# Two-layer HGRN2 and gMLP trunk with squared-ReLU MLPs

A Trainium2 kernel in Tile, and a series of changes to it. Each change is traced through the code, then its result is given.

The kernel keeps the residual stream feature-major in the eight `hT` tiles, and token-major in `ht` for the last MLP, and runs 173 weight blocks, listed in `specs`, against the activations in `S1` and `S2`. For each block, DMAs on the Sync queue fill `raw` tiles; `split_weights` then writes a rounded float32r high half with ScalarE and the remainder with VectorE into `wt` tiles, and TensorE adds the high-by-high and cross products in PSUM, mostly in one two-bank tile per block. `take` hands out the tiles of one block after `prefetch` has traced those of the next, so loading and splitting overlap the matmuls. VectorE and ScalarE evacuate PSUM and, with GpSimd and TensorE, do the norms, the gated recurrence in chunks of 64, the spatial mixing and the MLP activations. Tile derives every semaphore from the tile accesses, and pools with a fixed slot count per tag bound how far the loads run ahead.

## The reference

~~~python
import jax, jax.numpy as jnp
from jax import lax
import numpy as np
D_MODEL = 2048
BATCH = 1
SEQ = 256
DEPTH = 2
CHUNK = 64
N_MIXERS = 2
N_HGRN_LAYERS = (DEPTH + 1) // 2
N_GMLP_LAYERS = DEPTH // 2
HGRN_EXPAND = 128
HGRN_HEADS = D_MODEL // HGRN_EXPAND
FORGET_DIM = HGRN_HEADS * HGRN_EXPAND
HGRN_HEAD_V = D_MODEL // HGRN_HEADS
HGRN_IN_WIDTH = 2 * FORGET_DIM + 2 * D_MODEL
GMLP_BLOCK = 128
GMLP_HALF = D_MODEL
GMLP_GROUPS = 16
GMLP_GROUP_DIM = GMLP_HALF // GMLP_GROUPS
D_FF = 4 * D_MODEL
NORM_EPS = 1e-6
kernel_name = "hgrn2_gmlp_interleaved_trunk"
def rms_norm(x, gain):
    xf = x.astype(jnp.float32)
    y = xf * lax.rsqrt(jnp.mean(xf * xf, axis=-1, keepdims=True) + NORM_EPS)
    return (y * gain.astype(jnp.float32)).astype(x.dtype)
def layer_norm(x, gain, bias):
    xf = x.astype(jnp.float32)
    mu = jnp.mean(xf, axis=-1, keepdims=True)
    xc = xf - mu
    y = xc * lax.rsqrt(jnp.mean(xc * xc, axis=-1, keepdims=True) + NORM_EPS)
    return (y * gain.astype(jnp.float32) + bias.astype(jnp.float32)).astype(x.dtype)
def hgrn2_mixer(h, w_in, w_out, g_norm, lb):
    B, S, _ = h.shape
    proj = h @ w_in
    q, f, i, g = jnp.split(proj, [FORGET_DIM, 2 * FORGET_DIM, 2 * FORGET_DIM + D_MODEL], axis=-1)
    q = jax.nn.silu(q.astype(jnp.float32))
    forget = lb + (1.0 - lb) * jax.nn.sigmoid(f.astype(jnp.float32))
    k = 1.0 - forget
    log_f = jnp.log(forget)
    v = i.astype(jnp.float32)
    nc = S // CHUNK
    def to_chunks(t, d):
        return t.reshape(B, nc, CHUNK, HGRN_HEADS, d).transpose(1, 0, 3, 2, 4)
    qc = to_chunks(q, HGRN_EXPAND)
    kc = to_chunks(k, HGRN_EXPAND)
    gc = to_chunks(log_f, HGRN_EXPAND)
    vc = to_chunks(v, HGRN_HEAD_V)
    causal = jnp.tril(jnp.ones((CHUNK, CHUNK), dtype=bool))
    def step(state, inp):
        q_t, k_t, g_t, v_t = inp
        b = jnp.cumsum(g_t, axis=2)
        o_inter = jnp.einsum('bhtd,bhde->bhte', q_t * jnp.exp(b), state)
        rel = b[:, :, :, None, :] - b[:, :, None, :, :]
        decay = jnp.exp(jnp.where(causal[:, :, None], rel, -jnp.inf))
        scores = jnp.einsum('bhtd,bhtsd,bhsd->bhts', q_t, decay, k_t)
        o = o_inter + jnp.einsum('bhts,bhse->bhte', scores, v_t)
        b_last = b[:, :, -1:, :]
        new_state = (jnp.exp(b_last[:, :, 0, :])[..., None] * state
                     + jnp.einsum('bhsd,bhse->bhde', k_t * jnp.exp(b_last - b), v_t))
        return new_state, o
    state0 = jnp.zeros((B, HGRN_HEADS, HGRN_EXPAND, HGRN_HEAD_V), jnp.float32)
    _, o = lax.scan(step, state0, (qc, kc, gc, vc))
    o = o.transpose(1, 0, 3, 2, 4).reshape(B, S, HGRN_HEADS, HGRN_HEAD_V)
    o = o * lax.rsqrt(jnp.mean(o * o, axis=-1, keepdims=True) + NORM_EPS) * g_norm.astype(jnp.float32)
    gate = jax.nn.silu(g.astype(jnp.float32)).reshape(B, S, HGRN_HEADS, HGRN_HEAD_V)
    o = (o * gate).reshape(B, S, D_MODEL).astype(h.dtype)
    return o @ w_out
def gmlp_mixer(h, w_in, w_out, ln_gain, ln_bias, w_spatial, b_spatial):
    B, S, _ = h.shape
    z = jax.nn.gelu(h @ w_in, approximate=False)
    u, v = jnp.split(z, 2, axis=-1)
    v = layer_norm(v, ln_gain, ln_bias)
    nb = S // GMLP_BLOCK
    v = v.reshape(B, nb, GMLP_BLOCK, GMLP_GROUPS, GMLP_GROUP_DIM)
    chunk_id = jnp.arange(GMLP_BLOCK) // CHUNK
    mask = chunk_id[None, :] <= chunk_id[:, None]
    w = jnp.where(mask[None], w_spatial, 0)
    mixed = jnp.einsum('gts,bnsgc->bntgc', w, v) + b_spatial.T[None, None, :, :, None]
    out = u * mixed.reshape(B, S, GMLP_HALF)
    return out @ w_out
def sq_relu_mlp(h, w1, w2):
    a = jax.nn.relu(h @ w1)
    return (a * a) @ w2
def setup_inputs(seed: int = 0) -> dict:
    key = jax.random.key(seed)
    ks = jax.random.split(key, 16)
    f32 = jnp.float32
    nrm = lambda k, shape, scale: jax.random.normal(k, shape, f32) * scale
    return {
        "x": nrm(ks[0], (BATCH, SEQ, D_MODEL), 1.0),
        "norm_mix": 1.0 + nrm(ks[1], (DEPTH, D_MODEL), 0.05),
        "norm_mlp": 1.0 + nrm(ks[2], (DEPTH, D_MODEL), 0.05),
        "final_norm": 1.0 + nrm(ks[3], (D_MODEL,), 0.05),
        "hgrn_w_in": nrm(ks[4], (N_HGRN_LAYERS, D_MODEL, HGRN_IN_WIDTH), D_MODEL ** -0.5),
        "hgrn_w_out": nrm(ks[5], (N_HGRN_LAYERS, D_MODEL, D_MODEL), D_MODEL ** -0.5),
        "hgrn_g_norm": 1.0 + nrm(ks[6], (N_HGRN_LAYERS, HGRN_HEAD_V), 0.05),
        "hgrn_lb_logits": nrm(ks[7], (DEPTH + 1, FORGET_DIM), 0.5),
        "gmlp_w_in": nrm(ks[8], (N_GMLP_LAYERS, D_MODEL, 2 * GMLP_HALF), D_MODEL ** -0.5),
        "gmlp_w_out": nrm(ks[9], (N_GMLP_LAYERS, GMLP_HALF, D_MODEL), GMLP_HALF ** -0.5),
        "gmlp_ln_gain": 1.0 + nrm(ks[10], (N_GMLP_LAYERS, GMLP_HALF), 0.05),
        "gmlp_ln_bias": nrm(ks[11], (N_GMLP_LAYERS, GMLP_HALF), 0.02),
        "gmlp_w_spatial": nrm(ks[12], (N_GMLP_LAYERS, GMLP_GROUPS, GMLP_BLOCK, GMLP_BLOCK), GMLP_BLOCK ** -0.5),
        "gmlp_b_spatial": 1.0 + nrm(ks[13], (N_GMLP_LAYERS, GMLP_GROUPS, GMLP_BLOCK), 0.1),
        "mlp_w1": nrm(ks[14], (DEPTH, D_MODEL, D_FF), D_MODEL ** -0.5),
        "mlp_w2": nrm(ks[15], (DEPTH, D_FF, D_MODEL), D_FF ** -0.5),
    }
def reference(x, norm_mix, norm_mlp, final_norm, hgrn_w_in, hgrn_w_out, hgrn_g_norm,
              hgrn_lb_logits, gmlp_w_in, gmlp_w_out, gmlp_ln_gain, gmlp_ln_bias,
              gmlp_w_spatial, gmlp_b_spatial, mlp_w1, mlp_w2):
    lb_table = jnp.cumsum(jax.nn.softmax(hgrn_lb_logits.astype(jnp.float32), axis=0), axis=0)
    h = x
    for i in range(DEPTH):
        j = i // N_MIXERS
        hn = rms_norm(h, norm_mix[i])
        if i % N_MIXERS == 0:
            mix = hgrn2_mixer(hn, hgrn_w_in[j], hgrn_w_out[j], hgrn_g_norm[j], lb_table[i])
        else:
            mix = gmlp_mixer(hn, gmlp_w_in[j], gmlp_w_out[j], gmlp_ln_gain[j], gmlp_ln_bias[j],
                             gmlp_w_spatial[j], gmlp_b_spatial[j])
        h = h + mix.astype(h.dtype)
        h = h + sq_relu_mlp(rms_norm(h, norm_mlp[i]), mlp_w1[i], mlp_w2[i]).astype(h.dtype)
    return rms_norm(h, final_norm)
_drawn_inputs = setup_inputs
def setup_inputs(seed=0):
    import zlib
    import numpy as np
    out = dict(_drawn_inputs(seed))
    spreads = {}
    factors = {'gmlp_ln_gain': 3.694, 'gmlp_ln_bias': 8.0}
    for name, (base, spread) in spreads.items():
        noise = np.random.default_rng([zlib.crc32(name.encode()), seed]).standard_normal(out[name].shape)
        drawn = base * np.exp(spread * noise) if base else spread * noise
        out[name] = __import__('jax').numpy.asarray(drawn.astype(out[name].dtype))
    for name, factor in factors.items():
        out[name] = (out[name] * factor).astype(out[name].dtype)
    return out
~~~

## The kernel

This version passes the check below.

~~~python
from contextlib import ExitStack, nullcontext
import concourse.bass as bass
import concourse.tile as tile
from concourse import mybir
from concourse._compat import with_exitstack
from concourse.masks import make_identity
F32 = mybir.dt.float32
FR = mybir.dt.float32r
U8 = mybir.dt.uint8
AF = mybir.ActivationFunctionType
ALU = mybir.AluOpType
PSUM = bass.MemoryType.PSUM
P = 128
T = 256
D = 2048
KT = D // P
NP = KT // 2
FF = 8192
EPS = 1e-6
ECAP = 2.0e9
WARM = 7
PRIO_EV = 100
PRIO = 50
def f32(ap):
    return ap.bitcast(F32)
@with_exitstack
def trunk(ctx: ExitStack, tc: tile.TileContext, x, norm_mix, norm_mlp, final_norm, hgrn_w_in, hgrn_w_out,
          hgrn_g_norm, hgrn_lb_logits, gmlp_w_in, gmlp_w_out, gmlp_ln_gain, gmlp_ln_bias, gmlp_w_spatial,
          gmlp_b_spatial, mlp_w1, mlp_w2, level_masks, out):
    nc = tc.nc
    V, S, G, M = nc.vector, nc.scalar, nc.gpsimd, nc.tensor
    cp = ctx.enter_context(tc.tile_pool(name="cp", bufs=1))
    rawp = ctx.enter_context(tc.tile_pool(name="rawp", bufs=3))
    wtp = ctx.enter_context(tc.tile_pool(name="wtp", bufs=5))
    evp = ctx.enter_context(tc.tile_pool(name="evp", bufs=2))
    psw = ctx.enter_context(tc.tile_pool(name="psw", bufs=2, space=PSUM))
    pss = ctx.enter_context(tc.tile_pool(name="pss", bufs=4, space=PSUM))
    def bank(name):
        return pss.tile([P, 512], F32, tag="ps", name=name)
    ident = cp.tile([P, P], F32, name="ident")
    make_identity(nc, ident)
    ones = cp.tile([P, P], F32, name="ones")
    G.memset(ones, 1.0)
    onesr = cp.tile([P, P], FR, name="onesr")
    V.tensor_copy(onesr, ones)
    epsc = cp.tile([P, 1], F32, name="epsc")
    G.memset(epsc, EPS)
    mhalf = cp.tile([P, 4], F32, name="mhalf")
    G.memset(mhalf, -0.5)
    mone = cp.tile([P, 4], F32, name="mone")
    G.memset(mone, -1.0)
    hT = [cp.tile([P, 2, T], F32, name=f"hT{i}") for i in range(NP)]
    S1 = [cp.tile([P, 2, 512], FR, name=f"s1_{i}") for i in range(NP)]
    S2 = [cp.tile([P, 2, 512], FR, name=f"s2_{i}") for i in range(NP)]
    specs = []
    def add(w, r0, cols, width=256):
        for c in cols:
            specs.append((w, r0, c * width, width))
    for hp in range(NP):
        for s in (1, 0, 2, 3):
            specs.append((hgrn_w_in[0], 0, s * D + hp * 256, 256))
    add(hgrn_w_out[0], 0, range(8))
    for g in range(4):
        add(mlp_w1[0], 0, range(g * 8, g * 8 + 8))
        add(mlp_w2[0], g * D, range(8))
    add(gmlp_w_in[0], 0, range(4, 8), 512)
    add(gmlp_w_in[0], 0, range(8))
    add(gmlp_w_out[0], 0, range(8))
    for g in range(4):
        add(mlp_w1[1], 0, range(g * 8, g * 8 + 8))
        if g < 3:
            add(mlp_w2[1], g * D, range(4), 512)
        else:
            add(mlp_w2[1], g * D, range(3), 512)
            add(mlp_w2[1], g * D, range(6, 8))
    ready = {}
    state = {"load": 0, "use": 0}
    def load_part(n, raw, k0, k1):
        w, r0, c0, width = specs[n]
        kr = 2048 // width
        nc.sync.dma_start(
            out=raw[:, k0 % kr:k0 % kr + k1 - k0, :],
            in_=w[r0 + k0 * P:r0 + k1 * P, c0:c0 + width].rearrange("(k p) n -> p k n", p=P))
    def raw_tile(n, c):
        raw = rawp.tile([P, 2048], F32, tag="raw", name=f"raw{n}_{c}")
        return raw.rearrange("p (k n) -> p k n", n=specs[n][3])
    def split_weights(n, raw, q, parts=1):
        width = specs[n][3]
        kw = 1024 // width
        wt = wtp.tile([P, 2048], FR, tag="wt", name=f"wt{n}_{q}").rearrange("p (k n) -> p k n", k=kw)
        src = raw[:, kw * (q % 2):kw * (q % 2) + kw, :]
        with tc.high_priority(offset=PRIO if n > 1 else 0):
            for i in range(parts):
                kk = slice(i * kw // parts, (i + 1) * kw // parts)
                S.copy(wt[:, kk, 0:width], src[:, kk, :])
                V.tensor_tensor(wt[:, kk, width:2 * width], src[:, kk, :], f32(wt[:, kk, 0:width]), op=ALU.subtract)
        ready.setdefault(n, []).append(wt)
    def prefetch():
        n = state["load"]
        if n >= len(specs):
            return
        state["load"] = n + 1
        kr = 2048 // specs[n][3]
        for c in range(KT // kr):
            raw = raw_tile(n, c)
            load_part(n, raw, kr * c, kr * c + kr)
            for q in range(2):
                split_weights(n, raw, 2 * c + q)
    def take():
        n = state["use"]
        state["use"] = n + 1
        while state["load"] <= n + 1 and state["load"] < len(specs):
            prefetch()
        return ready.pop(n), psw.tile([P, 2, 512], F32, tag="pw", name=f"pw{n}")
    def mm_feat(pt, wts, xs, ks=range(KT)):
        for k in ks:
            wt = wts[k // 4][:, k % 4, :]
            xk = xs[k // 2][:, k % 2, :]
            for n in range(2):
                M.matmul(pt[:, n, :], lhsT=wt[:, n * P:(n + 1) * P], rhs=xk, start=(k == 0), stop=False)
                M.matmul(pt[:, n, 256:512], lhsT=wt[:, 256 + n * P:256 + (n + 1) * P], rhs=xk[:, 0:256],
                         start=False, stop=(k == KT - 1))
    def mm_tok(pt, wts, xs):
        for k in range(KT):
            wt = wts[k // 4][:, k % 4, :]
            xk = xs[k // 2][:, k % 2, :]
            for n in range(2):
                pn = pt[:, n, :]
                M.matmul(pn, lhsT=xk[:, n * P:(n + 1) * P], rhs=wt, start=(k == 0), stop=False)
                M.matmul(pn[:, 256:512], lhsT=xk[:, 256 + n * P:256 + (n + 1) * P], rhs=wt[:, 0:256],
                         start=False, stop=(k == KT - 1))
    def mm_wide(pt, wts, xs):
        for k in range(KT):
            wt = wts[k // 2][:, k % 2, :]
            xk = xs[k // 2][:, k % 2, :]
            for n in range(2):
                hi, lo = xk[:, n * P:(n + 1) * P], xk[:, 256 + n * P:256 + (n + 1) * P]
                M.matmul(pt[:, n, :], lhsT=hi, rhs=wt[:, 0:512], start=(k == 0), stop=False)
                M.matmul(pt[:, n, :], lhsT=hi, rhs=wt[:, 512:1024], start=False, stop=False)
                M.matmul(pt[:, n, :], lhsT=lo, rhs=wt[:, 0:512], start=False, stop=(k == KT - 1))
    def evac(pt, name, dst=None, tag="z", R=None):
        tb = evp.tile([P, 2, T], F32, tag="tb", name=f"tb_{name}")
        if dst is None:
            dst = evp.tile([P, 2, T], F32, tag=tag, name=f"z_{name}")
        with tc.high_priority(offset=PRIO_EV):
            S.copy(tb, pt[:, :, 256:512])
            V.tensor_tensor(dst, pt[:, :, 0:256], tb, op=ALU.add)
        if R is not None:
            V.tensor_tensor(dst, dst, R.unsqueeze(1).to_broadcast([P, 2, T]), op=ALU.mult)
        return dst
    def evac_tok(pt, name, dst, col):
        tb = evp.tile([P, 2, T], F32, tag="tb", name=f"tb_{name}")
        for j in range(2):
            with tc.high_priority(offset=PRIO_EV):
                S.activation(tb[:, j, :], pt[:, j, 256:512], AF.Copy, scale=col[:, j:j + 1])
                V.scalar_tensor_tensor(dst[:, j, :], pt[:, j, 0:256], col[:, j:j + 1], tb[:, j, :],
                                       op0=ALU.mult, op1=ALU.add)
    def split(dst, src):
        S.copy(dst[:, :, 0:256], src)
        V.tensor_tensor(dst[:, :, 256:512], src, f32(dst[:, :, 0:256]), op=ALU.subtract)
    def gained(dst, src, col):
        tg = late2.tile([P, 2, T], F32, tag="a", name="tg")
        for j in range(2):
            G.tensor_scalar(tg[:, j, :], src[:, j, :], col[:, j:j + 1], None, op0=ALU.mult)
        split(dst, tg)
    masks = cp.tile([P, 5, P], U8, name="masks")
    rows0 = cp.tile([32, P], F32, name="rows0")
    rows = cp.tile([81, P], F32, name="rows")
    cols0 = cp.tile([P, 32], F32, name="cols0")
    cols = cp.tile([P, 81], F32, name="cols")
    if WARM:
        wps = bank("wps")
        for i in range(WARM):
            M.matmul(wps[:, 0:P], lhsT=ones, rhs=ones, start=True, stop=True)
    warm = cp.tile([P, 1], F32, name="warm")
    S.activation(warm, epsc, AF.Exp)
    R0 = cp.tile([P, T], F32, name="R0")
    r0c = cp.tile([P, 2], F32, name="r0c")
    with tc.tile_pool(name="x0", bufs=1) as x0, tc.tile_pool(name="x1", bufs=2) as x1:
        xt = [x0.tile([P, 2, 512], F32, name=f"xt{c}") for c in range(4)]
        ssp = x0.tile([P, 2, 4], F32, name="ssp")
        nc.scalar.dma_start(out=rows0, in_=norm_mix.rearrange("l (k p) -> (l k) p", p=P))
        raws = [[raw_tile(0, 0), raw_tile(0, 1)],
                [raw_tile(1, 0), x0.tile([P, 8, 256], F32, name="raw1_1")]]
        for c in range(4):
            for h in range(2 if c == 0 else 1):
                w = 256 if c == 0 else 512
                nc.sync.dma_start(out=xt[c][:, :, h * w:(h + 1) * w],
                                  in_=x[0, :, c * 512 + h * w:c * 512 + (h + 1) * w].rearrange("(a p) d -> p a d", p=P))
                if c == 0:
                    load_part(0, raws[0][0], 2 * h, 2 * h + 2)
            for n in range(2):
                if n or c:
                    load_part(n, raws[n][c // 2], 4 * c, 4 * c + 4)
        pw = [psw.tile([P, 2, 512], F32, tag="pw", name=f"pw{n}") for n in range(2)]
        pc = bank("pc0")
        M.transpose(pc[:, 0:32], rows0, ident[0:32, 0:32])
        V.tensor_copy(cols0, pc[:, 0:32])
        for c in range(4):
            for i in (2 * c, 2 * c + 1):
                pt = bank(f"xT{i}")
                for k in range(2):
                    o = (2 * i + k) % 4
                    for j in range(2):
                        M.transpose(pt[:, k * T + j * P:k * T + (j + 1) * P], xt[c][:, j, o * P:(o + 1) * P], ident)
                for k in range(2):
                    g = cols0[:, 2 * i + k:2 * i + k + 1]
                    ptk = pt[:, k * T:(k + 1) * T]
                    S.activation(S1[i][:, k, 0:256], ptk, AF.Copy, scale=g)
                    V.scalar_tensor_tensor(S1[i][:, k, 256:512], ptk, g, f32(S1[i][:, k, 0:256]),
                                           op0=ALU.mult, op1=ALU.subtract)
                if i % 2:
                    S.copy(hT[i].rearrange("p a t -> p (a t)"), pt)
                else:
                    V.tensor_copy(hT[i].rearrange("p a t -> p (a t)"), pt)
            for n in range(2):
                split_weights(n, raws[n][c // 2], c, parts=1 if c or n else 2)
                mm_feat(pw[n], ready[n], S1, range(4 * c, 4 * c + 4))
        state["load"] = state["use"] = 2
        nc.sync.dma_start(out=rows[0:32, :], in_=norm_mlp.rearrange("l (k p) -> (l k) p", p=P))
        nc.sync.dma_start(out=rows[32:80, :], in_=hgrn_lb_logits.rearrange("l (k p) -> (l k) p", p=P))
        nc.sync.dma_start(out=rows[80:81, :], in_=hgrn_g_norm)
        mf32 = x0.tile([P, 5, P], F32, name="mf32")
        nc.sync.dma_start(out=mf32, in_=level_masks.rearrange("l p t -> p l t"))
        G.tensor_copy(masks, mf32)
        pc = bank("pc")
        M.transpose(pc[:, 0:81], rows, ident[0:81, 0:81])
        V.tensor_copy(cols, pc[:, 0:81])
        for c in range(4):
            for j in range(2):
                junk = x1.tile([P, 512], F32, tag="junk", name=f"junk{c}{j}")
                if j:
                    V.scalar_tensor_tensor(junk, xt[c][:, j, :], 1.0, xt[c][:, j, :], op0=ALU.mult, op1=ALU.mult,
                                           accum_out=ssp[:, j, c:c + 1])
                else:
                    S.activation(junk, xt[c][:, j, :], AF.Square, accum_out=ssp[:, j, c:c + 1])
        s2 = x0.tile([P, 2, 2], F32, name="s2")
        V.tensor_tensor(s2, ssp[:, :, 0:2], ssp[:, :, 2:4], op=ALU.add)
        ms = x0.tile([P, 2], F32, name="ms")
        V.tensor_tensor(ms, s2[:, :, 0], s2[:, :, 1], op=ALU.add)
        V.tensor_scalar(ms, ms, 1.0 / D, EPS, op0=ALU.mult, op1=ALU.add)
        G.tensor_tensor(r0c, ms, mhalf[:, 0:2], op=ALU.pow)
    def spread(R, col, name):
        pq = bank(f"pb_{name}")
        for j in range(2):
            dg = evp.tile([P, P], F32, tag="dg", name=f"dg_{name}{j}")
            V.tensor_scalar(dg, ident, col[:, j:j + 1], None, op0=ALU.mult)
            M.matmul(pq[:, j * P:(j + 1) * P], lhsT=ones, rhs=dg, start=True, stop=True)
        S.copy(R, pq[:, 0:T])
    lbw = cp.tile([P, 6, KT], F32, name="lbw")
    lg = cols[:, 32:80].rearrange("p (l h) -> p l h", l=3)
    V.tensor_tensor(lbw[:, 0, :], lg[:, 0, :], lg[:, 1, :], op=ALU.max)
    V.tensor_tensor(lbw[:, 0, :], lbw[:, 0, :], lg[:, 2, :], op=ALU.max)
    for l in range(3):
        V.tensor_tensor(lbw[:, 1 + l, :], lg[:, l, :], lbw[:, 0, :], op=ALU.subtract)
    S.activation(lbw[:, 1:4, :], lbw[:, 1:4, :], AF.Exp)
    V.tensor_tensor(lbw[:, 4, :], lbw[:, 1, :], lbw[:, 2, :], op=ALU.add)
    V.tensor_tensor(lbw[:, 4, :], lbw[:, 4, :], lbw[:, 3, :], op=ALU.add)
    V.reciprocal(lbw[:, 5, :], lbw[:, 4, :])
    lb = cp.tile([P, KT], F32, name="lb")
    V.tensor_tensor(lb, lbw[:, 1, :], lbw[:, 5, :], op=ALU.mult)
    a4 = cp.tile([P, KT], F32, name="a4")
    V.tensor_scalar(a4, lb, -0.25, 0.25, op0=ALU.mult, op1=ALU.add)
    ma4 = cp.tile([P, KT], F32, name="ma4")
    V.tensor_scalar(ma4, a4, -1.0, None, op0=ALU.mult)
    gn2 = cp.tile([P, 1], F32, name="gn2")
    V.tensor_scalar(gn2, cols[:, 80:81], 0.5, None, op0=ALU.mult)
    with tc.tile_pool(name="hg", bufs=1) as hg, tc.tile_pool(name="hg2", bufs=2) as hg2:
        reset = hg.tile([P, 8, 64], F32, name="reset")
        G.memset(reset, 1.0)
        G.memset(reset[:, :, 0:1], 0.0)
        Pm = [hg.tile([P, 2, 3, P], F32, name=f"Pm{i}") for i in range(2)]
        for t in Pm:
            G.memset(t, 0.0)
        def wide(pool, tag, name):
            return pool.tile([P, 2, T], F32, tag=tag, name=f"{tag}_{name}")
        def flat(t):
            return t.rearrange("p a t -> p (a t)")
        for hp in range(NP):
            h0 = 2 * hp
            if hp:
                wts, pt = take()
                mm_feat(pt, wts, S1)
            else:
                pt = pw[0]
                prefetch()
                spread(R0, r0c, "a")
            zf = evac(pt, f"f{hp}", R=R0)
            e = wide(hg, "e", hp)
            S.activation(e, zf, AF.Exp, scale=-1.0)
            V.tensor_scalar(flat(e), flat(e), ECAP, None, op0=ALU.min)
            thf = wide(hg, "thf", hp)
            S.activation(thf, zf, AF.Tanh, scale=0.5)
            l1 = wide(hg, "l1", hp)
            l2 = wide(hg, "gx", f"l2_{hp}")
            with tc.high_priority(offset=PRIO_EV):
                for j in range(2):
                    S.activation(l1[:, j, :], e[:, j, :], AF.Ln, scale=lb[:, h0 + j:h0 + j + 1], bias=1.0)
                ln = S.activation(l2, e, AF.Ln, bias=1.0)
            if hp:
                pending(ln)
            V.tensor_tensor(l1, l1, l2, op=ALU.subtract)
            c = wide(hg, "c", hp)
            V.tensor_tensor_scan(flat(c), reset.rearrange("p a b -> p (a b)"), flat(l1), 0.0,
                                 op0=ALU.mult, op1=ALU.add)
            k = wide(hg, "k", hp)
            for j in range(2):
                V.tensor_scalar(k[:, j, :], thf[:, j, :], ma4[:, h0 + j:h0 + j + 1], a4[:, h0 + j:h0 + j + 1],
                                op0=ALU.mult, op1=ALU.add)
            if hp:
                wts, pt = take()
                mm_feat(pt, wts, S1)
            else:
                pt = pw[1]
            zq = evac(pt, f"q{hp}", R=R0)
            thq = wide(hg, "thf", f"q{hp}")
            S.activation(thq, zq, AF.Tanh, scale=0.5)
            q = wide(hg, "q", hp)
            V.scalar_tensor_tensor(flat(q), flat(thq), 1.0, flat(zq), op0=ALU.add, op1=ALU.mult)
            Gs = []
            for h in (32, 16, 8):
                dl = wide(hg2, "dl", f"{hp}_{h}")
                cv = flat(c).rearrange("p (b j i) -> p b j i", j=2, i=h)
                dv = flat(dl).rearrange("p (b j i) -> p b j i", j=2, i=h)
                nb = 256 // h
                ref = cv[:, :, 0, h - 1:h].to_broadcast([P, nb, h])
                V.tensor_tensor(dv[:, :, 0, :], ref, cv[:, :, 0, :], op=ALU.subtract)
                V.tensor_tensor(dv[:, :, 1, :], cv[:, :, 1, :], ref, op=ALU.subtract)
                S.activation(dl, dl, AF.Exp)
                gl = wide(hg2, "gl", f"{hp}_{h}")
                gv = flat(gl).rearrange("p (b j i) -> p b j i", j=2, i=h)
                for j, src in ((0, k), (1, q)):
                    sv = flat(src).rearrange("p (b j i) -> p b j i", j=2, i=h)
                    V.tensor_tensor(gv[:, :, j, :], dv[:, :, j, :], sv[:, :, j, :], op=ALU.mult)
                Gs.append((gl, gl))
            dd = wide(hg2, "dl", f"{hp}_d")
            cv = flat(c).rearrange("p (b i) -> p b i", i=8)
            V.tensor_tensor(flat(dd).rearrange("p (b i) -> p b i", i=8), cv,
                            cv[:, :, 3:4].to_broadcast([P, 64, 8]), op=ALU.subtract)
            qd = wide(hg, "qd", hp)
            kd = wide(hg, "kd", hp)
            S.activation(qd, dd, AF.Exp)
            S.activation(kd, dd, AF.Exp, scale=-1.0)
            V.tensor_tensor(qd, qd, q, op=ALU.mult)
            V.tensor_tensor(kd, kd, k, op=ALU.mult)
            Gs.append((kd, qd))
            de = wide(hg2, "dl", f"{hp}_e")
            c8 = flat(c).rearrange("p (b i) -> p b i", i=64)
            V.tensor_tensor(flat(de).rearrange("p (b i) -> p b i", i=64), c8[:, :, 63:64].to_broadcast([P, 8, 64]),
                            c8, op=ALU.subtract)
            ek = wide(hg, "l1", f"ek{hp}")
            S.activation(ek, de, AF.Exp)
            eq = wide(hg, "e", f"eq{hp}")
            S.activation(eq, c, AF.Exp)
            def ch(t):
                return t.rearrange("p a (m i) -> p a m i", i=64)
            g64 = wide(hg, "g64", hp)
            V.tensor_tensor(ch(g64)[:, :, 0::2, :], ch(ek)[:, :, 0::2, :], ch(k)[:, :, 0::2, :], op=ALU.mult)
            V.tensor_tensor(ch(g64)[:, :, 1::2, :], ch(eq)[:, :, 1::2, :], ch(q)[:, :, 1::2, :], op=ALU.mult)
            Gs.append((g64, g64))
            gx = wide(hg, "gx", hp)
            V.tensor_tensor(ch(gx)[:, :, 0::3, :], ch(g64)[:, :, 0::3, :],
                            ch(eq)[:, :, 1:3, 63:64].to_broadcast([P, 2, 2, 64]), op=ALU.mult)
            V.tensor_tensor(ch(gx)[:, :, 1, :], ch(ek)[:, :, 1, :], ch(k)[:, :, 1, :], op=ALU.mult)
            V.tensor_tensor(ch(gx)[:, :, 2, :], ch(eq)[:, :, 2, :], ch(q)[:, :, 2, :], op=ALU.mult)
            pm = Pm[hp % 2]
            for li, (kl, ql) in enumerate(Gs):
                sc = bank(f"sc{hp}_{li}")
                scv = sc.rearrange("p (a b t) -> p a b t", a=2, b=2)
                for j in range(2):
                    for b in range(2):
                        M.matmul(scv[:, j, b, :], lhsT=kl[:, j, b * P:(b + 1) * P], rhs=ql[:, j, b * P:(b + 1) * P],
                                 start=True, stop=True)
                V.copy_predicated(pm[:, :, 0::2, :],
                                  masks[:, li:li + 1, :].unsqueeze(1).to_broadcast([P, 2, 2, P]), scv)
            sx = bank(f"sx{hp}")
            sxv = sx.rearrange("p (a t) -> p a t", a=4)
            for j in range(2):
                M.matmul(sxv[:, j, :], lhsT=gx[:, j, 0:P], rhs=gx[:, j, P:T], start=True, stop=True)
            S.copy(pm[:, :, 1, :], sxv[:, 0:2, :])
            wts, pt = take()
            mm_tok(pt, wts, S1)
            v = wide(hg2, "v", hp)
            evac_tok(pt, f"i{hp}", v, r0c)
            po = bank(f"po{hp}")
            pov = po.rearrange("p (a t) -> p a t", a=2)
            for j in range(2):
                M.matmul(pov[:, j, :], lhsT=v[:, 0, j * P:(j + 1) * P], rhs=pm[:, j, 0:2, :], start=True, stop=False)
                M.matmul(pov[:, j, P:T], lhsT=v[:, 1, j * P:(j + 1) * P], rhs=pm[:, j, 2, :], start=False, stop=True)
            o2 = wide(hg, "e", f"o2_{hp}")
            S.activation(o2, pov, AF.Square)
            pn = bank(f"pn{hp}")
            o2s = hg.tile([P, 2, 512], FR, tag="o2s", name=f"o2s{hp}")
            S.copy(o2s[:, 0, :], flat(o2))
            V.tensor_tensor(o2s[:, 1, :], flat(o2), f32(o2s[:, 0, :]), op=ALU.subtract)
            for j in range(2):
                M.matmul(pn, lhsT=onesr, rhs=o2s[:, j, :], start=(j == 0), stop=(j == 1))
            wts, pt = take()
            mm_feat(pt, wts, S1)
            zg = evac(pt, f"g{hp}", R=R0)
            sg = wide(hg, "sg", hp)
            S.activation(sg, zg, AF.Tanh, scale=0.5)
            V.scalar_tensor_tensor(flat(sg), flat(sg), 1.0, flat(zg), op0=ALU.add, op1=ALU.mult)
            def norm(ln=None, hp=hp, po=po, pn=pn, sg=sg):
                rs = wide(hg, "qd", f"rs{hp}")
                with tc.issue_after(ln.ins) if ln is not None else nullcontext(), tc.high_priority(offset=PRIO_EV):
                    S.activation(flat(rs), pn, AF.Ln, scale=1.0 / P, bias=epsc)
                S.activation(rs, rs, AF.Exp, scale=-0.5)
                on = wide(hg, "kd", f"on{hp}")
                V.scalar_tensor_tensor(flat(on), po, gn2, flat(rs), op0=ALU.mult, op1=ALU.mult)
                V.tensor_tensor(on, on, sg, op=ALU.mult)
                split(S2[hp], on)
            pending = norm
        pending()
    late = ctx.enter_context(tc.tile_pool(name="late", bufs=1))
    late2 = ctx.enter_context(tc.tile_pool(name="late2", bufs=2))
    class Stats:
        def __init__(self, name):
            self.name = name
            self.acc = late.tile([P, 2, T], F32, tag="ssacc", name=f"ss_{name}")
        def put(self, i):
            if i == 0:
                S.activation(self.acc, hT[0], AF.Square)
            else:
                sq = late2.tile([P, 2, T], F32, tag="a", name=f"sq_{self.name}{i}")
                S.activation(sq, hT[i], AF.Square)
                G.tensor_tensor(self.acc, self.acc, sq, op=ALU.add)
        def column(self, power):
            tot = late.tile([P, T], F32, tag="sstot", name=f"tot_{self.name}")
            G.tensor_tensor(tot, self.acc[:, 0, :], self.acc[:, 1, :], op=ALU.add)
            pq = bank(f"pq_{self.name}")
            for j in range(2):
                M.matmul(pq[:, j:j + 1], lhsT=tot[:, j * P:(j + 1) * P], rhs=ones[:, 0:1], start=True, stop=True)
            m = late.tile([P, 2], F32, name=f"m_{self.name}")
            V.tensor_scalar(m, pq[:, 0:2], 1.0 / D, EPS, op0=ALU.mult, op1=ALU.add)
            col = late.tile([P, 2], F32, name=f"col_{self.name}")
            G.tensor_tensor(col, m, power[:, 0:2], op=ALU.pow)
            return col
    def out_proj(stats, gain0):
        for i in range(NP):
            wts, pt = take()
            mm_feat(pt, wts, S2)
            y = evac(pt, f"op{i}")
            V.tensor_tensor(hT[i], hT[i], y, op=ALU.add)
            stats.put(i)
            gained(S1[i], hT[i], cols[:, gain0 + 2 * i:gain0 + 2 * i + 2])
    def ff_in():
        for i in range(NP):
            wts, pt = take()
            mm_feat(pt, wts, S1)
            z = evac(pt, f"ff{i}")
            a = late2.tile([P, 2, T], F32, tag="a", name=f"a{i}")
            V.scalar_tensor_tensor(a.rearrange("p a t -> p (a t)"), z.rearrange("p a t -> p (a t)"), 0.0,
                                   z.rearrange("p a t -> p (a t)"), op0=ALU.max, op1=ALU.mult)
            split(S2[i], a)
    st = Stats("c")
    out_proj(st, 0)
    st_c = st
    R2 = late.tile([P, T], F32, name="R2")
    st = Stats("d")
    ym = tc.tile_pool(name="ym", bufs=1)
    yacc = ym.__enter__().tile([P, NP, 2, T], F32, name="yacc")
    for g in range(4):
        ff_in()
        if g == 0:
            spread(R2, st_c.column(mone), "c")
        for i in range(NP):
            wts, pt = take()
            mm_feat(pt, wts, S2)
            if g == 0:
                evac(pt, f"w2_{g}_{i}", dst=yacc[:, i])
            else:
                y = evac(pt, f"w2_{g}_{i}")
                V.tensor_tensor(yacc[:, i], yacc[:, i], y, op=ALU.add)
            if g == 3:
                y2 = late2.tile([P, 2, T], F32, tag="a", name=f"y2_{i}")
                V.tensor_tensor(y2, yacc[:, i], R2.unsqueeze(1).to_broadcast([P, 2, T]), op=ALU.mult)
                V.tensor_tensor(hT[i], hT[i], y2, op=ALU.add)
                st.put(i)
                gained(S1[i], hT[i], cols0[:, 16 + 2 * i:16 + 2 * i + 2])
    ym.__exit__(None, None, None)
    R1 = late.tile([P, T], F32, name="R1")
    with tc.tile_pool(name="gm", bufs=1) as gm, tc.tile_pool(name="gm2", bufs=2) as gm2:
        vt = gm.tile([P, 2, D], F32, name="vt")
        ws = vt[:, 0, :].rearrange("p (g s) -> p g s", g=KT)
        nc.sync.dma_start(out=ws, in_=gmlp_w_spatial[0].rearrange("g t s -> t g s"))
        bb = gm.tile([P, KT, P], F32, name="bb")
        nc.sync.dma_start(out=bb.rearrange("p g t -> p (g t)"),
                          in_=gmlp_b_spatial.rearrange("o g t -> o (g t)").partition_broadcast(P))
        wsT = gm.tile([P, KT, P], F32, name="wsT")
        for g4 in range(4):
            pb = bank(f"wsT{g4}")
            for g in range(4):
                M.transpose(pb[:, g * P:(g + 1) * P], ws[:, g4 * 4 + g, :], ident)
            S.copy(wsT[:, g4 * 4:g4 * 4 + 4, :].rearrange("p g t -> p (g t)"), pb)
        G.memset(wsT[64:128, :, 0:64], 0.0)
        bst = gm.tile([P, 2, 4, 6], F32, name="bst")
        for i in range(4):
            wts, pt = take()
            mm_wide(pt, wts, S1)
            if i == 0:
                r1c = st.column(mhalf)
            if i == 1:
                spread(R1, r1c, "d")
            for j in range(2):
                vs = vt[:, j, i * 512:(i + 1) * 512]
                with tc.high_priority(offset=PRIO_EV):
                    S.activation(vs, pt[:, j, :], AF.Gelu, scale=r1c[:, j:j + 1])
                V.bn_stats(bst[:, j, i, :], vs)
        mv = gm.tile([P, 2, 2], F32, name="mv")
        for j in range(2):
            V.bn_aggr(mv[:, j, :], bst[:, j].rearrange("p a b -> p (a b)"))
        vr = gm.tile([P, 2], F32, name="vr")
        V.tensor_scalar(vr, mv[:, :, 1], EPS, None, op0=ALU.add)
        lr = gm.tile([P, 2], F32, name="lr")
        G.tensor_tensor(lr, vr, mhalf[:, 0:2], op=ALU.pow)
        for i in range(NP):
            gb = gm2.tile([P, 2, 256], F32, tag="gb", name=f"gb{i}")
            nc.sync.dma_start(out=gb[:, 0, :], in_=gmlp_ln_gain[:, i * 256:(i + 1) * 256].partition_broadcast(P))
            nc.sync.dma_start(out=gb[:, 1, :], in_=gmlp_ln_bias[:, i * 256:(i + 1) * 256].partition_broadcast(P))
            sl = vt[:, :, i * 256:(i + 1) * 256]
            for j in range(2):
                V.tensor_scalar(sl[:, j, :], sl[:, j, :], mv[:, j, 0:1], lr[:, j:j + 1],
                                op0=ALU.subtract, op1=ALU.mult)
            V.tensor_tensor(sl, sl, gb[:, 0:1, :].to_broadcast([P, 2, 256]), op=ALU.mult)
            V.tensor_tensor(sl, sl, gb[:, 1:2, :].to_broadcast([P, 2, 256]), op=ALU.add)
        for i in range(NP):
            wts, pt = take()
            mm_feat(pt, wts, S1)
            z = evac(pt, f"u{i}", R=R1)
            S.activation(z, z, AF.Gelu)
            pm = bank(f"mix{i}")
            pmv = pm.rearrange("p (a b t) -> p a b t", a=2, b=2)
            for j in range(2):
                g = 2 * i + j
                for b in range(2):
                    M.matmul(pmv[:, j, b, :], lhsT=vt[:, b, g * P:(g + 1) * P], rhs=wsT[:, g, :],
                             start=True, stop=True)
            mx = late2.tile([P, 2, T], F32, tag="a", name=f"mx{i}")
            V.tensor_tensor(mx.rearrange("p a (b t) -> p a b t", b=2), pmv,
                            bb[:, 2 * i:2 * i + 2, :].unsqueeze(2).to_broadcast([P, 2, 2, P]), op=ALU.add)
            V.tensor_tensor(z, z, mx, op=ALU.mult)
            split(S2[i], z)
    st = Stats("e")
    out_proj(st, 16)
    fin = ctx.enter_context(tc.tile_pool(name="fin", bufs=1))
    fin2 = ctx.enter_context(tc.tile_pool(name="fin2", bufs=2))
    ht = fin.tile([P, 2, D], F32, name="ht")
    for i in range(NP):
        for k in range(2):
            pb = bank(f"hTT{i}{k}")
            for j in range(2):
                M.transpose(pb[:, j * P:(j + 1) * P], hT[i][:, k, j * P:(j + 1) * P], ident)
            o = (2 * i + k) * P
            S.copy(ht[:, :, o:o + P], pb[:, 0:T].rearrange("p (a d) -> p a d", a=2))
    fnb = fin.tile([P, D], F32, name="fnb")
    nc.sync.dma_start(out=fnb, in_=final_norm.rearrange("(o d) -> o d", o=1).partition_broadcast(P))
    ssf = fin.tile([P, 2, 5], F32, name="ssf")
    pre = fin.tile([P, 2], F32, name="pre")
    mf = fin.tile([P, 2], F32, name="mf")
    rf = fin.tile([P, 2], F32, name="rf")
    def normed(hs, c0, width, i, j):
        jk = fin2.tile([P, 512], F32, tag="jk", name=f"jk{i}{j}")
        S.activation(jk[:, 0:width], hs, AF.Square, accum_out=ssf[:, j, i:i + 1])
        V.tensor_tensor(hs, hs, fnb[:, c0:c0 + width], op=ALU.mult)
    def wide_rows(pt, g, i):
        for j in range(2):
            hs = ht[:, j, i * 512:(i + 1) * 512]
            with tc.high_priority(offset=PRIO_EV):
                V.scalar_tensor_tensor(hs, pt[:, j, :], r2c[:, j:j + 1], hs, op0=ALU.mult, op1=ALU.add)
            if g == 3:
                normed(hs, i * 512, 512, i, j)
    def last_rows(pj, wts, i, j):
        for k in range(KT):
            wt = wts[k // 4][:, k % 4, :]
            xk = S2[k // 2][:, k % 2, :]
            hi, lo = xk[:, j * P:(j + 1) * P], xk[:, 256 + j * P:256 + (j + 1) * P]
            M.matmul(pj, lhsT=hi, rhs=wt[:, 0:256], start=(k == 0), stop=False)
            M.matmul(pj, lhsT=hi, rhs=wt[:, 256:512], start=False, stop=False)
            M.matmul(pj, lhsT=lo, rhs=wt[:, 0:256], start=False, stop=(k == KT - 1))
        c0 = 1536 + (i - 3) * 256
        hs = ht[:, j, c0:c0 + 256]
        V.scalar_tensor_tensor(hs, pj, r2c[:, j:j + 1], hs, op0=ALU.mult, op1=ALU.add)
        normed(hs, c0, 256, i, j)
    def finish(j):
        V.tensor_tensor(mf[:, j:j + 1], ssf[:, j, 4:5], pre[:, j:j + 1], op=ALU.add)
        V.tensor_scalar(mf[:, j:j + 1], mf[:, j:j + 1], 1.0 / D, EPS, op0=ALU.mult, op1=ALU.add)
        G.tensor_tensor(rf[:, j:j + 1], mf[:, j:j + 1], mhalf[:, 0:1], op=ALU.pow)
        for c, w in enumerate((512, 512, 512, 512)):
            hs = ht[:, j, c * 512:(c + 1) * 512]
            if c % 2:
                S.activation(hs, hs, AF.Copy, scale=rf[:, j:j + 1])
            else:
                V.tensor_scalar(hs, hs, rf[:, j:j + 1], None, op0=ALU.mult)
            (nc.sync, nc.scalar)[c % 2].dma_start(out=out[0, j * P:(j + 1) * P, c * 512:(c + 1) * 512], in_=hs)
    for g in range(4):
        ff_in()
        if g == 0:
            r2c = st.column(mone)
        for i in range(4 if g < 3 else 3):
            wts, pt = take()
            mm_wide(pt, wts, S2)
            wide_rows(pt, g, i)
    for i in (3, 4):
        wts, pt = take()
        if i == 4:
            s2 = fin.tile([P, 2, 2], F32, name="s2")
            V.tensor_tensor(s2, ssf[:, :, 0:2], ssf[:, :, 2:4], op=ALU.add)
            V.tensor_tensor(pre, s2[:, :, 0], s2[:, :, 1], op=ALU.add)
        for j in range(2):
            pj = pt[:, 0, 0:256] if j == 0 else bank(f"plast{i}")[:, 0:256]
            last_rows(pj, wts, i, j)
            if i == 4:
                finish(j)
_INS = ["x", "norm_mix", "norm_mlp", "final_norm", "hgrn_w_in", "hgrn_w_out", "hgrn_g_norm", "hgrn_lb_logits",
        "gmlp_w_in", "gmlp_w_out", "gmlp_ln_gain", "gmlp_ln_bias", "gmlp_w_spatial", "gmlp_b_spatial",
        "mlp_w1", "mlp_w2"]
def _level_masks():
    import numpy as np
    s = np.arange(P)[:, None]
    t = np.arange(P)[None, :]
    m = [(s // (2 * h) == t // (2 * h)) & (s % (2 * h) < h) & (t % (2 * h) >= h) for h in (32, 16, 8)]
    m.append((s // 8 == t // 8) & (s <= t))
    m.append((s < 64) & (t >= 64))
    return np.stack(m).astype(np.float32)
def kernel(**inputs):
    import numpy as np
    import concourse.bacc as bacc
    from concourse.bass_utils import run_bass_kernel_spmd
    nc = bacc.Bacc("TRN2", target_bir_lowering=False, num_devices=1)
    arrays, args = {}, []
    for name in _INS:
        a = np.ascontiguousarray(inputs[name])
        arrays[f"in_{name}"] = a
        args.append(nc.dram_tensor(f"in_{name}", a.shape, mybir.dt.from_np(a.dtype), kind="ExternalInput").ap())
    lm = _level_masks()
    arrays["level_masks"] = lm
    args.append(nc.dram_tensor("level_masks", lm.shape, mybir.dt.from_np(lm.dtype), kind="ExternalInput").ap())
    args.append(nc.dram_tensor("out_0", (1, T, D), F32, kind="ExternalOutput").ap())
    with tile.TileContext(nc, schedule_with_timeline_sim=True) as tc:
        trunk(tc, *args)
    r = run_bass_kernel_spmd(nc, [arrays], core_ids=[0])
    return r.results[0]["out_0"]
~~~

## The check

Each version is built for the chip and then run in the instruction-level simulator with its race detector on. The run must end, and the outputs must be finite and agree with the reference within bounds. A version can fail by a data race (a PSUM bank conflict among them), a semaphore race, a deadlock, NaN or inf, wrong values, a read of memory that it has not written, or a refusal by the build. The simulator fills memory that was never written with NaN and refuses most reads of bytes that still belong to an earlier tile. Tile gives a tile its slot at its first write; tiles of one tag take their slots in the order in which the code first writes them, while other ready work may be reordered; a deadlock over slots is found when the kernel is built.

## Change 1, to the kernel above

This one passes the check and is taken as given; some later changes start from it.

~~~diff
--- before.py
+++ after.py
@@ -95,6 +95,16 @@
                 S.copy(wt[:, kk, 0:width], src[:, kk, :])
                 V.tensor_tensor(wt[:, kk, width:2 * width], src[:, kk, :], f32(wt[:, kk, 0:width]), op=ALU.subtract)
         ready.setdefault(n, []).append(wt)
+    def split_on_dma(n):
+        w, r0, c0, width = specs[n]
+        kw = 1024 // width
+        for q in range(KT // kw):
+            wt = pool["d"].tile([P, 2048], FR, tag="wd", name=f"wd{n}_{q}").rearrange("p (k n) -> p k n", k=kw)
+            src = w[r0 + q * kw * P:r0 + (q + 1) * kw * P, c0:c0 + width].rearrange("(k p) n -> p k n", p=P)
+            G.dma_start(out=wt[:, :, 0:width], in_=src)
+            S.activation(wt[:, :, width:2 * width], f32(wt[:, :, 0:width]), AF.Copy, scale=-1.0)
+            G.dma_start(out=wt[:, :, width:2 * width], in_=src, accum_op=ALU.add)
+            ready.setdefault(n, []).append(wt)
     def prefetch():
         n = state["load"]
         if n >= len(specs):
~~~

## Change 2, on top of change 1

This one passes the check and is taken as given; some later changes start from it.

~~~diff
--- before.py
+++ after.py
@@ -99,7 +99,7 @@
         w, r0, c0, width = specs[n]
         kw = 1024 // width
         for q in range(KT // kw):
-            wt = pool["d"].tile([P, 2048], FR, tag="wd", name=f"wd{n}_{q}").rearrange("p (k n) -> p k n", k=kw)
+            wt = wtp.tile([P, 2048], FR, tag="wt", name=f"wt{n}_{q}").rearrange("p (k n) -> p k n", k=kw)
             src = w[r0 + q * kw * P:r0 + (q + 1) * kw * P, c0:c0 + width].rearrange("(k p) n -> p k n", p=P)
             G.dma_start(out=wt[:, :, 0:width], in_=src)
             S.activation(wt[:, :, width:2 * width], f32(wt[:, :, 0:width]), AF.Copy, scale=-1.0)
~~~

## Change 3, on top of change 1

~~~diff
--- before.py
+++ after.py
@@ -75,6 +75,7 @@
             add(mlp_w2[1], g * D, range(6, 8))
     ready = {}
     state = {"load": 0, "use": 0}
+    pool = {}
     def load_part(n, raw, k0, k1):
         w, r0, c0, width = specs[n]
         kr = 2048 // width
@@ -110,6 +111,9 @@
         if n >= len(specs):
             return
         state["load"] = n + 1
+        if 42 <= n < 104 and n % 3 == 2:
+            split_on_dma(n)
+            return
         kr = 2048 // specs[n][3]
         for c in range(KT // kr):
             raw = raw_tile(n, c)
@@ -424,6 +428,8 @@
         pending()
     late = ctx.enter_context(tc.tile_pool(name="late", bufs=1))
     late2 = ctx.enter_context(tc.tile_pool(name="late2", bufs=2))
+    pd = tc.tile_pool(name="wtd", bufs=4)
+    pool["d"] = pd.__enter__()
     class Stats:
         def __init__(self, name):
             self.name = name
@@ -489,6 +495,7 @@
                 st.put(i)
                 gained(S1[i], hT[i], cols0[:, 16 + 2 * i:16 + 2 * i + 2])
     ym.__exit__(None, None, None)
+    pd.__exit__(None, None, None)
     R1 = late.tile([P, T], F32, name="R1")
     with tc.tile_pool(name="gm", bufs=1) as gm, tc.tile_pool(name="gm2", bufs=2) as gm2:
         vt = gm.tile([P, 2, D], F32, name="vt")
~~~

The change sends every third weight block from 42 up to 103 through `split_on_dma`, with its tiles in a four-slot pool `wtd` opened before `out_proj` and closed after `ym`. Two things are to be checked: whether `wtd` fits in SBUF beside `ym` and the other open pools, and whether every `split_on_dma` call and every matmul that reads a `wd` tile falls within the life of `wtd`.

When `ym` opens, seven SBUF pools are live. Per partition, `cp` holds 64 KiB in `S1` and `S2`, 16 KiB in `hT` and about 5.3 KiB of small tiles; `rawp` is 3 × 8 KiB, `wtp` 5 × 8 KiB, `evp` 9 KiB, `late` about 5.2 KiB and `late2` 4 KiB. These six make about 167.5 KiB. `split_on_dma` now draws `[P, 2048]` four-byte tiles under `wd`, so the four slots of `wtd` add 32 KiB and the sum is about 199.5 KiB.

The Trainium skill, "SBUF — State Buffer", gives about 208 KiB usable, so about 8.5 KiB remain. `yacc` is `[P, NP, 2, T]` in F32: 8 × 2 × 256 × 4 bytes, or 16 KiB. `ym` cannot be placed.

The selected blocks are 44, 47, up to 101, each prefetched by the `take` of the block before it. `pool["d"]` is set before `out_proj` takes block 32, and block 101 is multiplied before `pd.__exit__`. The lifetime holds; the build stops on space for `ym`.

Verdict: the build refuses it.

Result: the version was refused by the build.

~~~text
ValueError: Not enough space for pool "ym" with 16 kb per partition, max_allocated=0 in MemoryType.SB. There was 8.3125 kb per partition left
  Pool allocated at kernel.py:478
  line 658, in kernel: trunk(tc, *args)
~~~

## Change 4, on top of change 1

This one passes the check and is taken as given; some later changes start from it.

~~~diff
--- before.py
+++ after.py
@@ -75,6 +75,7 @@
             add(mlp_w2[1], g * D, range(6, 8))
     ready = {}
     state = {"load": 0, "use": 0}
+    pool = {}
     def load_part(n, raw, k0, k1):
         w, r0, c0, width = specs[n]
         kr = 2048 // width
@@ -98,13 +99,16 @@
     def split_on_dma(n):
         w, r0, c0, width = specs[n]
         kw = 1024 // width
-        for q in range(KT // kw):
+        for q in range(3):
             wt = pool["d"].tile([P, 2048], FR, tag="wd", name=f"wd{n}_{q}").rearrange("p (k n) -> p k n", k=kw)
             src = w[r0 + q * kw * P:r0 + (q + 1) * kw * P, c0:c0 + width].rearrange("(k p) n -> p k n", p=P)
             G.dma_start(out=wt[:, :, 0:width], in_=src)
-            S.activation(wt[:, :, width:2 * width], f32(wt[:, :, 0:width]), AF.Copy, scale=-1.0)
+            with tc.high_priority(offset=PRIO):
+                S.activation(wt[:, :, width:2 * width], f32(wt[:, :, 0:width]), AF.Copy, scale=-1.0)
             G.dma_start(out=wt[:, :, width:2 * width], in_=src, accum_op=ALU.add)
             ready.setdefault(n, []).append(wt)
+    def on_dma(n):
+        return 42 <= n < 104 and n % 3 == 2
     def prefetch():
         n = state["load"]
         if n >= len(specs):
@@ -424,6 +428,8 @@
         pending()
     late = ctx.enter_context(tc.tile_pool(name="late", bufs=1))
     late2 = ctx.enter_context(tc.tile_pool(name="late2", bufs=2))
+    pd = tc.tile_pool(name="wtd", bufs=3)
+    pool["d"] = pd.__enter__()
     class Stats:
         def __init__(self, name):
             self.name = name
@@ -489,6 +495,7 @@
                 st.put(i)
                 gained(S1[i], hT[i], cols0[:, 16 + 2 * i:16 + 2 * i + 2])
     ym.__exit__(None, None, None)
+    pd.__exit__(None, None, None)
     R1 = late.tile([P, T], F32, name="R1")
     with tc.tile_pool(name="gm", bufs=1) as gm, tc.tile_pool(name="gm2", bufs=2) as gm2:
         vt = gm.tile([P, 2, D], F32, name="vt")
~~~

## Change 5, on top of change 2

~~~diff
--- before.py
+++ after.py
@@ -31,7 +31,7 @@
     V, S, G, M = nc.vector, nc.scalar, nc.gpsimd, nc.tensor
     cp = ctx.enter_context(tc.tile_pool(name="cp", bufs=1))
     rawp = ctx.enter_context(tc.tile_pool(name="rawp", bufs=3))
-    wtp = ctx.enter_context(tc.tile_pool(name="wtp", bufs=5))
+    wtp = ctx.enter_context(tc.tile_pool(name="wtp", bufs=8))
     evp = ctx.enter_context(tc.tile_pool(name="evp", bufs=2))
     psw = ctx.enter_context(tc.tile_pool(name="psw", bufs=2, space=PSUM))
     pss = ctx.enter_context(tc.tile_pool(name="pss", bufs=4, space=PSUM))
@@ -75,6 +75,7 @@
             add(mlp_w2[1], g * D, range(6, 8))
     ready = {}
     state = {"load": 0, "use": 0}
+    pool = {}
     def load_part(n, raw, k0, k1):
         w, r0, c0, width = specs[n]
         kr = 2048 // width
@@ -110,6 +111,9 @@
         if n >= len(specs):
             return
         state["load"] = n + 1
+        if n >= 40 and n % 3 == 2:
+            split_on_dma(n)
+            return
         kr = 2048 // specs[n][3]
         for c in range(KT // kr):
             raw = raw_tile(n, c)
~~~

The change raises `wtp` from five to eight slots and sends every third weight block from 40 onward through `split_on_dma`, which draws on `wtp`. Two things are to be checked: whether the larger `wtp` fits in SBUF beside the pools open in every phase, `hg` and `gm` included, and whether the DMA-written halves of each `wt` tile sum to the weight for both block widths.

A `wt` tile is `[P, 2048]` of four bytes, 8 KiB per partition, so `bufs=8` makes `wtp` 64 KiB. Beside it stand `cp` at about 85.3 KiB (64 in `S1` and `S2`, 16 in `hT`), `rawp` at 24 KiB and `evp` at 9 KiB, about 182.3 KiB together. The Trainium skill, "SBUF — State Buffer", puts usable space at about 208 KiB, which leaves about 25.7 KiB.

The first pool opened on top is `x0`. It holds four `xt` tiles of 4 KiB, `raw1_1` of 8 KiB, `mf32` of 2.5 KiB and three small tiles: about 26.6 KiB, more than remains. `hg`, with 34 KiB of tiles, would not fit either, but its `with` comes after that of `x0`, so `x0` is met first.

The halves themselves are right. For width 256 `kw` is 4 and for 512 it is 2; the high half is a rounded copy, the low half starts as its negation, and the accumulating DMA adds the weight. The build is refused at `x0`.

Verdict: the build refuses it.

Result: the version was refused by the build.

~~~text
ValueError: Not enough space for pool "x0" with 26.59375 kb per partition, max_allocated=0 in MemoryType.SB. There was 25.5 kb per partition left
  Pool allocated at kernel.py:193
  line 655, in kernel: trunk(tc, *args)
~~~

## Change 6, on top of change 4

~~~diff
--- before.py
+++ after.py
@@ -99,7 +99,7 @@
     def split_on_dma(n):
         w, r0, c0, width = specs[n]
         kw = 1024 // width
-        for q in range(3):
+        for q in range(KT // kw):
             wt = pool["d"].tile([P, 2048], FR, tag="wd", name=f"wd{n}_{q}").rearrange("p (k n) -> p k n", k=kw)
             src = w[r0 + q * kw * P:r0 + (q + 1) * kw * P, c0:c0 + width].rearrange("(k p) n -> p k n", p=P)
             G.dma_start(out=wt[:, :, 0:width], in_=src)
@@ -114,6 +114,9 @@
         if n >= len(specs):
             return
         state["load"] = n + 1
+        if n >= 40 and n % 3 == 2:
+            split_on_dma(n)
+            return
         kr = 2048 // specs[n][3]
         for c in range(KT // kr):
             raw = raw_tile(n, c)
@@ -428,8 +431,7 @@
         pending()
     late = ctx.enter_context(tc.tile_pool(name="late", bufs=1))
     late2 = ctx.enter_context(tc.tile_pool(name="late2", bufs=2))
-    pd = tc.tile_pool(name="wtd", bufs=3)
-    pool["d"] = pd.__enter__()
+    pool["d"] = ctx.enter_context(tc.tile_pool(name="wtd", bufs=5))
     class Stats:
         def __init__(self, name):
             self.name = name
@@ -495,7 +497,6 @@
                 st.put(i)
                 gained(S1[i], hT[i], cols0[:, 16 + 2 * i:16 + 2 * i + 2])
     ym.__exit__(None, None, None)
-    pd.__exit__(None, None, None)
     R1 = late.tile([P, T], F32, name="R1")
     with tc.tile_pool(name="gm", bufs=1) as gm, tc.tile_pool(name="gm2", bufs=2) as gm2:
         vt = gm.tile([P, 2, D], F32, name="vt")
~~~

The change has `split_on_dma` make all tiles of a block, calls it for every third block from 40 onward, and keeps a five-slot `wtd` open to the end of the kernel. Two things are to be checked: whether the eight `wd` tiles of a 512-wide block can pass through five slots, and whether `wtd` fits in SBUF beside `ym`, `gm` and `fin` in turn.

A 512-wide block such as 104 has `kw = 2`, so `range(KT // kw)` makes eight `wd` tiles. `mm_wide` reads `wts[k // 2]` with `k` rising, so tile q has its last reader at k = 2q + 1. Tile q + 5 waits for the release of tile q, whose readers need no tile beyond q. Eight tiles pass through five slots without a circle.

`wtd` is entered on `ctx` before `ym` and stays open. Its five slots of 8 KiB take 40 KiB. Already open are `cp` at about 85.3 KiB, `rawp` 24, `wtp` 40, `evp` 9, `late` about 5.2 and `late2` 4, about 167.5 KiB. With `wtd` the sum is about 207.5 of roughly 208 KiB usable, so about half a KiB is left. `yacc` alone is 8 × 2 × 256 × 4 bytes, 16 KiB, and `ym` has no room.

`gm`, with 16 KiB in `vt` and 8 each in `bb` and `wsT`, and `fin`, with 16 in `ht`, meet the same shortage, but both open after `ym`. The build is refused at `ym`.

Verdict: the build refuses it.

Result: the version was refused by the build.

~~~text
ValueError: Not enough space for pool "ym" with 16 kb per partition, max_allocated=0 in MemoryType.SB. There was 0.3125 kb per partition left
  Pool allocated at kernel.py:480
  line 659, in kernel: trunk(tc, *args)
~~~

## Change 7, on top of change 1

~~~diff
--- before.py
+++ after.py
@@ -75,6 +75,7 @@
             add(mlp_w2[1], g * D, range(6, 8))
     ready = {}
     state = {"load": 0, "use": 0}
+    pool = {}
     def load_part(n, raw, k0, k1):
         w, r0, c0, width = specs[n]
         kr = 2048 // width
@@ -110,6 +111,9 @@
         if n >= len(specs):
             return
         state["load"] = n + 1
+        if n >= 40 and n % 3 == 2:
+            split_on_dma(n)
+            return
         kr = 2048 // specs[n][3]
         for c in range(KT // kr):
             raw = raw_tile(n, c)
@@ -424,6 +428,7 @@
         pending()
     late = ctx.enter_context(tc.tile_pool(name="late", bufs=1))
     late2 = ctx.enter_context(tc.tile_pool(name="late2", bufs=2))
+    pool["d"] = ctx.enter_context(tc.tile_pool(name="wtd", bufs=5))
     class Stats:
         def __init__(self, name):
             self.name = name
~~~

The change sends every third weight block from 40 onward through `split_on_dma`, with its tiles in a five-slot pool `wtd` that stays open from before `out_proj` to the end of the kernel. Two things are to be checked: whether `pool["d"]` is set before the first `split_on_dma` call, and whether `wtd` fits in SBUF beside the pools open in each later phase, `ym` and `gm` included.

Blocks 0 and 1 are multiplied in the `x0` section, 2 to 31 are taken in the `hg` section and 32 to 39 in the first `out_proj`. `take` of block n prefetches up to n + 1, and 41 is the first n from 40 on with `n % 3 == 2`. So the first `split_on_dma` call comes in the `take` of block 40, in the first `ff_in`. `pool["d"]` is assigned before `out_proj(st, 0)`, and the name is bound.

`split_on_dma` draws `[P, 2048]` four-byte tiles under `wd`, so five slots make `wtd` 40 KiB per partition. When `ym` opens, `cp` holds about 85.3 KiB, `rawp` 24, `wtp` 40, `evp` 9, `late` about 5.2 and `late2` 4: about 167.5 KiB. Adding `wtd` gives about 207.5 KiB of the roughly 208 KiB usable.

About half a KiB remains, while `yacc` needs 8 × 2 × 256 × 4 bytes, 16 KiB. `gm`, with 32 KiB in `vt`, `bb` and `wsT`, would not fit beside `wtd` either, but it opens after `ym` closes. The build is refused at `ym`.

Verdict: the build refuses it.

Result: the version was refused by the build.

~~~text
ValueError: Not enough space for pool "ym" with 16 kb per partition, max_allocated=0 in MemoryType.SB. There was 0.3125 kb per partition left
  Pool allocated at kernel.py:477
  line 656, in kernel: trunk(tc, *args)
~~~

## Change 8, on top of change 4

~~~diff
--- before.py
+++ after.py
@@ -114,6 +114,13 @@
         if n >= len(specs):
             return
         state["load"] = n + 1
+        if on_dma(n + 1):
+            split_on_dma(n + 1)
+        if on_dma(n):
+            raw = raw_tile(n, 1)
+            load_part(n, raw, 12, 16)
+            split_weights(n, raw, 3)
+            return
         kr = 2048 // specs[n][3]
         for c in range(KT // kr):
             raw = raw_tile(n, c)
~~~

The change makes `prefetch` start three tiles of a selected block through `split_on_dma` one block early, and load that block's last quarter through `raw_tile` and `split_weights` in its own turn. Two things are to be checked: whether `ready[n]` holds the four quarters in the order `mm_feat` indexes them, and whether the three `wd` slots come free in time for the next selected block.

`on_dma` selects blocks 44, 47, up to 101, all 256 wide with `kw = 4`. `prefetch` of block n - 1 calls `split_on_dma(n)`, which appends quarters 0, 1 and 2 to `ready[n]`. In its own turn block n loads `k` 12 to 15 into `raw[:, 4:8, :]`, since `12 % kr` is 4, and `split_weights(n, raw, 3)` reads exactly that part, `kw * (q % 2)` being 4, and appends quarter 3. `mm_feat` indexes `wts[k // 4]`, so the order is 0, 1, 2, 3, and nothing unwritten in `raw` is read.

Selected blocks are three apart. Block 47's three `wd` tiles are traced in the `take` of block 45, after the matmuls of block 44. Each waits for one of block 44's three tiles, whose matmuls depend on nothing of block 47, so the slots come free.

`wtd` is 24 KiB. With about 167.5 KiB in the other open pools and 16 KiB in `ym`, the sum is about 207.5 of roughly 208 KiB. Block 101 is multiplied before `ym` and then `wtd` close.

Verdict: it passes the check.

Result: the version passed the check.

## Change 9, on top of change 2

~~~diff
--- before.py
+++ after.py
@@ -110,6 +110,9 @@
         if n >= len(specs):
             return
         state["load"] = n + 1
+        if n >= 40 and n % 3 == 2:
+            split_on_dma(n)
+            return
         kr = 2048 // specs[n][3]
         for c in range(KT // kr):
             raw = raw_tile(n, c)
~~~

The change sends every third weight block from 40 onward through `split_on_dma`, whose tiles share the five `wt` slots of `wtp` with those of `split_weights`. Two things are to be checked: whether the first writes of `wt` tiles, by GpSimd DMA and by ScalarE, can follow code order without a slot deadlock, and whether the DMA-written halves sum to the weight for both block widths.

The five `wt` slots serve tiles in code order, whether the first write is the GpSimd DMA into `wt[:, :, 0:width]` or `S.copy` in `split_weights`. Each tile waits for a free slot, and one is free at the latest once the tile five before it and all earlier ones are released. The matmuls that read that earlier tile are taken with `k` rising, twice over the four tiles of a block in `last_rows`, so they need no tile five or more places later, and only activations from earlier blocks. The source of the first DMA is in DRAM, so it needs only its slot. A 512-wide block makes eight tiles; `mm_wide` finishes with tile q at k = 2q + 1, and that release admits tile q + 5. No wait closes a circle.

`kw` is 4 for width 256 and 2 for 512, giving four or eight tiles laid out as `mm_feat`, `mm_tok` and `mm_wide` index them. The Trainium skill, "DMA: Bandwidth & Descriptors", assigns casting and accumulating DMAs to GpSimd, and both DMAs are issued from `G`. ScalarE reads the landed high half and writes its exact negation, and the second DMA adds the weight. Tile orders these three by the tile, so high plus low is the weight, to the rounding of the low half, however the high half was rounded.

Verdict: it passes the check.

Result: the version passed the check.

## Change 10, on top of change 4

~~~diff
--- before.py
+++ after.py
@@ -99,7 +99,7 @@
     def split_on_dma(n):
         w, r0, c0, width = specs[n]
         kw = 1024 // width
-        for q in range(3):
+        for q in range(KT // kw):
             wt = pool["d"].tile([P, 2048], FR, tag="wd", name=f"wd{n}_{q}").rearrange("p (k n) -> p k n", k=kw)
             src = w[r0 + q * kw * P:r0 + (q + 1) * kw * P, c0:c0 + width].rearrange("(k p) n -> p k n", p=P)
             G.dma_start(out=wt[:, :, 0:width], in_=src)
@@ -114,6 +114,13 @@
         if n >= len(specs):
             return
         state["load"] = n + 1
+        if on_dma(n + 1):
+            split_on_dma(n + 1)
+        if on_dma(n):
+            raw = raw_tile(n, 1)
+            load_part(n, raw, 12, 16)
+            split_weights(n, raw, 3)
+            return
         kr = 2048 // specs[n][3]
         for c in range(KT // kr):
             raw = raw_tile(n, c)
~~~

The change has `split_on_dma` make all four tiles of a selected block one block early, while `prefetch` also loads that block's last quarter through `split_weights`. Two things are to be checked: whether the tiles that `mm_feat` indexes in `ready[n]` are the four quarters in order, and whether four `wd` tiles can pass through the three slots of `wtd` without a deadlock.

For a selected block, 44 to 101 in steps of three, `kw` is 4 and `range(KT // kw)` appends quarters 0 to 3 to `ready[n]` one block early. In its own turn the block appends a fifth tile, quarter 3 again, from `split_weights`. `mm_feat` indexes `wts[k // 4]` with `k` below 16, so it reads entries 0 to 3 only, the quarters in order. The fifth tile has only its ScalarE and VectorE accesses; its `wt` slot is released after them.

The fourth `wd` tile waits for the first, whose readers are the matmuls with `k` 0 to 3 of the same block. Those need only the first tile and the activations, and a slot is given at the first write, so other ready work proceeds meanwhile. After `k` = 3 the slot is free, the fourth tile is filled, and `k` 12 to 15 follow. Block 47's first tile likewise waits for block 44's second.

`wtd` is 24 KiB; with about 167.5 KiB in the other pools and 16 KiB in `ym` it fits in roughly 208 KiB.

Verdict: it passes the check.

Result: the version passed the check.
